# A change to a kernel

A Trainium2 kernel in raw Bass. Each change is traced through the code before it is run; then its result is given, and at the end why.

## The inputs

From the reference program:

~~~python
D_MODEL = 1024
BATCH = 1
SEQ = 1024
DEPTH = 2
CHUNK = 64
N_EVEN = (DEPTH + 1) // 2
N_ODD = DEPTH // 2
RMS_EPS = 1e-6
L2_EPS = 1e-6
F32 = jnp.float32
BRANCH_WIDTH = D_MODEL // 2
MIX_WIDTH = 2 * BRANCH_WIDTH
GDN_HEAD_DIM = 128
GDN_HEADS = BRANCH_WIDTH // GDN_HEAD_DIM
GDN_CONV = 4
SWA_HEAD_DIM = 64
SWA_Q_HEADS = BRANCH_WIDTH // SWA_HEAD_DIM
SWA_KV_HEADS = SWA_Q_HEADS // 4
SWA_KV_WIDTH = SWA_KV_HEADS * SWA_HEAD_DIM
SWA_WINDOW = 128
SWA_WINDOW_CHUNKS = SWA_WINDOW // CHUNK
REL_BUCKETS = 32
REL_MAX_DIST = SWA_WINDOW
S5_GROUP = 16
S5_GROUPS = BRANCH_WIDTH // S5_GROUP
S5_STATE = 64
RWKV_HEAD_DIM = 64
RWKV_HEADS = BRANCH_WIDTH // RWKV_HEAD_DIM
RWKV_DECAY_LORA = 64
RWKV_A_LORA = 64
RWKV_GN_EPS = 64e-5
RWKV_SHIFT_WIDTH = 3 * BRANCH_WIDTH + RWKV_DECAY_LORA + RWKV_A_LORA
EVEN_SIZES = (3 * BRANCH_WIDTH, GDN_HEADS, GDN_HEADS, BRANCH_WIDTH, BRANCH_WIDTH, SWA_KV_WIDTH, SWA_KV_WIDTH, BRANCH_WIDTH)
EVEN_COLS = sum(EVEN_SIZES)
~~~

The reference program's inputs, by name, type and shape:

~~~text
x: float32 [1, 1024, 1024]
even_norm: float32 [1, 1024]
even_w_in: float32 [1, 1024, 3336]
gdn_conv_w: float32 [1, 4, 1536]
gdn_a_log: float32 [1, 4]
gdn_dt_bias: float32 [1, 4]
gdn_out_norm: float32 [1, 128]
swa_q_norm: float32 [1, 64]
swa_k_norm: float32 [1, 64]
swa_sinks: float32 [1, 8]
even_w_out: float32 [1, 1024, 1024]
rel_bias: float32 [32, 8]
odd_norm: float32 [1, 1024]
odd_w_in: float32 [1, 1024, 3200]
s5_lambda_re: float32 [1, 32, 64]
s5_lambda_im: float32 [1, 32, 64]
s5_log_step: float32 [1, 32]
s5_b_re: float32 [1, 32, 64, 16]
s5_b_im: float32 [1, 32, 64, 16]
s5_c_re: float32 [1, 32, 16, 64]
s5_c_im: float32 [1, 32, 16, 64]
s5_d: float32 [1, 512]
s5_w_glu: float32 [1, 512, 1024]
rwkv_mu: float32 [1, 1664]
rwkv_w0: float32 [1, 512]
rwkv_w2: float32 [1, 64, 512]
rwkv_a0: float32 [1, 512]
rwkv_a2: float32 [1, 64, 512]
rwkv_k_k: float32 [1, 512]
rwkv_k_a: float32 [1, 512]
rwkv_r_k: float32 [1, 8, 64]
rwkv_ln_w: float32 [1, 512]
rwkv_ln_b: float32 [1, 512]
odd_w_out: float32 [1, 1024, 1024]
~~~

## The kernel

This version passes the check below. Parts that the changes do not touch are left out, as marked.

~~~python
from contextlib import ExitStack
import math
import numpy as np
import concourse.bass as bass
from concourse import mybir
F32 = mybir.dt.float32
F32R = mybir.dt.float32r
I32 = mybir.dt.int32
ALU = mybir.AluOpType
ACT = mybir.ActivationFunctionType
AX = mybir.AxisListType.X
D, T, P = 1024, 1024, 128
KT = D // P
NT = T // P
W = D // 2
WB = W // P
# ... lines 17 to 57 left out
    for at, n, scale, eps in ((0, 8, 1, 64 * RMS_EPS), (8, 2, 1 / 64, RMS_EPS), (10, 4, 128, 128 * L2_EPS), (14, 4, 1, L2_EPS)):
# ... lines 59 to 68 left out
class Core:
    def __init__(self, nc, ctx):
        self.nc, self.ctx = nc, ctx
        self.taken = []
        self.output_stored = [nc.alloc_semaphore(name=f"output_stored{i}") for i in range(3)]
        ctx.enter_context(nc.allow_non_contiguous_dma(reason="per-channel vectors"))
        self.base = -(-nc.sbuf_base // 64) * 64
# ... lines 76 to 101 left out
    def at(self, col, shape, rows=(0, P)):
        n = int(np.prod(shape))
        (lo, area), = [(lo, area) for lo, hi, area in self.areas if lo <= col and col + n <= hi]
        v = area[rows[0]:rows[1], col - lo:col - lo + n]
        if len(shape) == 1:
            return v
        names = "abcd"[:len(shape)]
        return v.rearrange(f"p ({' '.join(names)}) -> p {' '.join(names)}", **{x: s for x, s in zip(names[1:], shape[1:])})
# ... lines 110 to 113 left out
A_BIG = 4224
A_F = [20608 + 4096 * i for i in range(7)]
# ... lines 116 to 133 left out
def norm_transpose(co, tag, src, gain, ahead, first=None, kept=None, stored=()):
# ... lines 135 to 147 left out
    gained, summed, squared, rooted, inverted, scaled, turned, gained_x, high, low_even, low_odd, one_hot = (
# ... lines 149 to 252 left out
def project_ahead(co, tag, w, blocks, small=None):
    co.weights_in = [co.sem(f"{tag}_w{i}") for i in range(3)]
    co.small_in = co.sem(f"{tag}_small_in")
    loads = [(weight_slot(co, n), w[:, blocks[n][0]:blocks[n][0] + P].rearrange("(k p) n -> p k n", p=P), co.weights_in[n]) for n in range(3)]
# ... lines 257 to 278 left out
def side_by_side(co, *programs):
    of = lambda name: [program[name] for program in programs if name in program]
    with co.nc.Block() as block:
        @block.sync
        def _(sp):
            in_turn(sp, *of("sync"))
        @block.tensor
        def _(pe):
            in_turn(pe, *of("tensor"))
        @block.gpsimd
        def _(pool):
            in_turn(pool, *of("gpsimd"))
        @block.scalar
        def _(act):
            in_turn(act, *of("scalar"))
        @block.vector
        def _(dve):
            in_turn(dve, *of("vector"))
    for program in programs:
        co.release(program.get("old", ()))
# ... lines 299 to 305 left out
def project(co, tag, w, blocks, conv_w=None, small=None, mu=None, also=None, beside=None, glu=None):
# ... lines 307 to 322 left out
    cw_in, high, low, multiplied, evacuated, convolved, tanhed, finished, pads, dch = (
# ... lines 324 to 347 left out
    co.u_spilled, co.finished, co.small_out = spilled, finished, small_out
    co.convolved = convolved
    tmp_of = lambda n: tmp[0 if n in glu_no else post_no.get(n, 0) % 2]
    with nc.Block() as block:
# ... lines 352 to 373 left out
        def _(pe):
# ... lines 375 to 382 left out
            for n in range(NB):
# ... lines 384 to 388 left out
                pe.wait_ge(low, n + 1)
                if n >= 2 and n - 2 in evac_no:
                    pe.wait_ge(evacuated, evac_no[n - 2] + 1)
                if n in glu_no:
# ... lines 393 to 399 left out
                    if glu_no[n] == 0:
                        pe.wait_ge(glu["low"], WB)
# ... lines 402 to 422 left out
        def _(pool):
# ... lines 424 to 429 left out
            for n in range(NB):
                aside.upto(n - 0.5)
                pool.wait_ge(high, n + 1)
                nc.gpsimd.tensor_tensor(wl[n % 2], wr[n % NW], wh[n % 2].bitcast(F32), ALU.subtract).then_inc(low, 1)
# ... lines 434 to 436 left out
        def _(act):
            def high_part(n):
# ... lines 439 to 441 left out
                nc.scalar.activation(wh[n % 2], wr[n % NW], ACT.Copy).then_inc(high, 1)
# ... lines 443 to 464 left out
            for n, (col, kind, dst) in enumerate(blocks):
# ... lines 466 to 494 left out
                if n in post_no and n not in glu_no:
# ... lines 496 to 501 left out
                    nc.scalar.activation(t_, dst if kind == "conv" else out, ACT.Tanh).then_inc(tanhed, 1)
# ... lines 503 to 511 left out
        def _(dve):
# ... lines 513 to 522 left out
            for n, (col, kind, dst) in enumerate(blocks):
# ... lines 524 to 529 left out
                if kind == "shift":
                    link(nc.vector.tensor_tensor(dst, x[:, 3:3 + T], x[:, 4:4 + T], ALU.subtract))
                    nc.vector.scalar_tensor_tensor(dst, dst, mus[:, c:c + 1], x[:, 4:4 + T], ALU.mult, ALU.add).then_inc(convolved, 1)
                if kind == "conv":
# ... lines 534 to 536 left out
                    nc.vector.scalar_tensor_tensor(dst, x[:, 1:1 + T], cw[:, c, 0:1], dst, ALU.mult, ALU.add).then_inc(convolved, 1)
# ... lines 538 to 553 left out
def norm_blocks(co, tag, items, params, fetch=(), ahead=(), late=None, expand=None):
    nc = co.nc
    old = co.old_sems() if late is not None else []
    R, Q = 32, T // 4
    sq = [co.at(A_T + 1024 * i, (T,)) for i in range(3)]
    rows = co.at(A_T + 2048, (Q,))
    high, low = co.row_parts
# ... lines 561 to 566 left out
    paired, squared, summed, rooted, inverted, high_r, low_r, spread, normed, gated, fetched = (co.sem(f"{tag}_{x}") for x in (
# ... lines 568 to 570 left out
    gates = [n for n, item in enumerate(items) if item[3] is not None]
    with nc.Block() as block:
        if fetch or ahead:
            @block.sync
            def _(sp):
                for dst, src, sem in ahead:
                    sp.dma_start(dst, src).then_inc(sem, 16)
                if late is not None:
                    sp.dma_start(*late).then_inc(late_in, 16)
                for dst, src in fetch:
                    sp.dma_start(dst, src).then_inc(fetched, 16)
                if fetch:
                    sp.wait_ge(fetched, 16 * len(fetch))
        @block.scalar
        def _(act):
            for n, item in enumerate(items):
# ... lines 587 to 590 left out
                nc.scalar.activation(sq[n % 3], item[0], ACT.Square).then_inc(squared, 1)
# ... lines 592 to 594 left out
            for q, (_, of) in enumerate(quarters):
                nc.scalar.activation(high[:, of], rows, ACT.Copy, scale=own_quarter[:, q:q + 1]).then_inc(high_r, 1)
        @block.gpsimd
        def _(pool):
            for n in gates:
                pool.wait_ge(squared, n + 1)
# ... lines 601 to 603 left out
        def _(pe):
            for n, item in enumerate(items):
                pe.wait_ge(squared, n + 1)
# ... lines 607 to 623 left out
        def _(dve):
# ... lines 625 to 630 left out
            for q, (_, of) in enumerate(quarters):
                dve.wait_ge(high_r, q + 1)
                nc.vector.scalar_tensor_tensor(low[:, of], rows, own_quarter[:, q:q + 1], high[:, of].bitcast(F32), ALU.mult, ALU.subtract).then_inc(low_r, 1)
            for n, (x, group, gain, gate) in enumerate(items):
                dve.wait_ge(spread, n + 1)
                if gate is not None:
                    dve.wait_ge(gated, gates.index(n) + 1)
# ... lines 638 to 643 left out
    rows = slice(32 * b, 32 * b + 32)
    return nc.scalar.activation(dst[rows, first:first + 4, :], store[rows, first:first + 4, 32 * b:32 * b + 32], ACT.Copy)
def invert(co, tag, store, at, first_bank=0, four=False, pace=lambda t: t, paces={}, ready=None, free=None):
# ... lines 647 to 658 left out
    cleared, chain, x_ready, v_ready, zeroed, x_placed, v_placed, y_made, y_out, z_made, x10_out, z_out, yy_made, yy_out, zz_made, zz_out = (
        co.sem(f"{tag}_{x}") for x in ("cleared", "chain", "x_ready", "v_ready", "zeroed", "x_placed", "v_placed", "y_made", "y_out", "z_made",
                                       "x10_out", "z_out", "yy_made", "yy_out", "zz_made", "zz_out"))
    pace_of = lambda name: paces.get(name, pace)
    def gpsimd(pool):
# ... lines 664 to 667 left out
        nc.gpsimd.memset(v, 0.0).then_inc(cleared, 1)
        pool.wait_ge(cleared, 1)
        nc.gpsimd.memset(strided(v, 0, (B + 1, B)), 1.0).then_inc(cleared, 1)
# ... lines 671 to 673 left out
    def vector(dve):
# ... lines 675 to 678 left out
        if ready is not None:
            dve.wait_ge(*ready)
        link(nc.vector.transpose(strided(ub, 0, (1, B), (B, B)), strided(dc, 0, (1, B), (B, M))))
        dve.wait_ge(cleared, 2)
# ... lines 683 to 725 left out
    def scalar(act):
# ... lines 727 to 732 left out
        for h in range(2):
# ... lines 734 to 737 left out
            copy(ym[quarter[1], ms, :], bank(quarter[1], pair[h][0], 32), -1.0).then_inc(y_out, 1)
            copy(ym[quarter[3], ms, :], bank(quarter[3], pair[h][1], 32), -1.0).then_inc(y_out, 1)
# ... lines 740 to 747 left out
    def tensor(pe):
# ... lines 749 to 765 left out
        for h in range(2):
            yield step(35 + 2 * h)
            pe.wait_ge(x_ready, 1)
            if h and not four:
                pe.wait_ge(y_out, 2)
# ... lines 771 to 775 left out
        for h in range(2):
            yield step(40 + 3 * h)
            pe.wait_ge(v_ready, 1)
            pe.wait_ge(y_out, 4)
# ... lines 780 to 810 left out
    return dict(gpsimd=gpsimd, vector=vector, scalar=scalar, tensor=tensor, finished=finished, made=((zz_made, 4), (zz_out, 4)))
# ... lines 812 to 831 left out
def gdn_front(co, a_log, dt_bias):
# ... lines 833 to 848 left out
    rows = co.at(A_F[3] + 3072, (Q,))
    high, low = (co.rounded(f"k_rows_{n}", A_F[3] + 1024 * i, (T,)) for i, n in enumerate(("hi", "lo")))
# ... lines 851 to 859 left out
    loaded, on_act, on_dve, on_pe, squared, summed, rooted, inverted, high_r, low_r, spread, normed, cumulated, products, decayed, n_made, clipped, sliced, rowed, headed, dch = (
        co.sem(f"gdf_{x}") for x in ("loaded", "on_act", "on_dve", "on_pe", "squared", "summed", "rooted", "inverted", "high_r", "low_r", "spread", "normed",
                                     "cumulated", "products", "decayed", "n_made", "clipped", "sliced", "rowed", "headed", "dch"))
    co.n_sliced, co.n_made = sliced, n_made
# ... lines 864 to 867 left out
    def scalar(act):
        def square(n):
# ... lines 870 to 872 left out
            nc.scalar.activation(sq[n % 3], k[:, n, :], ACT.Square).then_inc(squared, 1)
# ... lines 874 to 899 left out
        for q, (_, of) in enumerate(quarters):
            nc.scalar.activation(high[:, of], rows, ACT.Copy, scale=own_quarter[:, q:q + 1]).then_inc(high_r, 1)
# ... lines 902 to 920 left out
    def tensor(pe):
        for n in range(HG):
            yield n + 2
            pe.wait_ge(squared, n + 1)
# ... lines 925 to 964 left out
    def vector(dve):
# ... lines 966 to 991 left out
        for q, (_, of) in enumerate(quarters):
            dve.wait_ge(high_r, q + 1)
            nc.vector.scalar_tensor_tensor(low[:, of], rows, own_quarter[:, q:q + 1], high[:, of].bitcast(F32), ALU.mult, ALU.subtract).then_inc(low_r, 1)
# ... lines 995 to 1010 left out
    return dict(sync=sync, scalar=scalar, tensor=tensor, vector=vector)
# ... lines 1012 to 1020 left out
    VN, R, S = co.at(G + 5120, (HG, P)), co.at(A_BIG + 15552, (HG, P)), co.at(A_T + 3072, (HG, P))
# ... lines 1022 to 1154 left out
    return dict(gpsimd=gpsimd, tensor=tensor, vector=vector, scalar=scalar)
def bias_beside(co, rel_bias, early):
# ... lines 1157 to 1160 left out
    co.skew = nc.dram_tensor("bias_by_query", (heads, 64 * 192), F32, kind="Internal").ap()
    tabled, hotted, tabulated, skewed = (co.sem(f"bias_{x}") for x in ("tabled", "hotted", "tabulated", "skewed"))
    def sync(sp):
        yield 3
        sp.dma_start(rb, rel_bias).then_inc(tabled, 16)
        loads = early(sp)
        due = next(loads)
        while due <= 6:
            yield due
            due = next(loads)
# ... lines 1171 to 1177 left out
        yield from loads
# ... lines 1179 to 1186 left out
    return dict(sync=sync, tensor=tensor, vector=vector)
# ... lines 1188 to 1193 left out
def swa_attend(co, sinks, zb, ahead):
# ... lines 1195 to 1207 left out
    scored, added, maxed, inverted, powered, normed, turned, pt_out, mixed, gated, dch = (
        co.sem(f"swa_{x}") for x in ("scored", "added", "maxed", "inverted", "powered", "normed", "turned", "pt_out", "mixed", "gated", "dch"))
# ... lines 1210 to 1212 left out
    def sync(sp):
# ... lines 1214 to 1222 left out
        for to, src, sem in ahead:
# ... lines 1224 to 1232 left out
    def tensor(pe):
# ... lines 1234 to 1238 left out
        for n in range(-1, steps + 1):
            if n >= 1:
# ... lines 1241 to 1251 left out
                last.then_inc(mixed, 1)
# ... lines 1253 to 1279 left out
    def vector(dve):
# ... lines 1281 to 1291 left out
        for n in range(-1, steps + 1):
            if n >= 1:
                yield 10 * n + 1
                dve.wait_ge(mixed, n)
# ... lines 1296 to 1320 left out
    def scalar(act):
# ... lines 1322 to 1327 left out
        for n in range(-1, steps):
# ... lines 1329 to 1332 left out
                nc.scalar.activation(es[i], es[i], ACT.Exp).then_inc(powered, 1)
                for m in range(C * WB):
                    nc.scalar.activation(sc[i][:, m, :], sc[i][:, m, :], ACT.Exp, bias=nm[i][:, m:m + 1], accum_out=sm[i][:, m:m + 1]).then_inc(powered, 1)
            if n >= 0:
                yield 10 * n + 7
                if n >= 2:
                    act.wait_ge(mixed, n - 1)
                for c in range(C):
                    act.wait_ge(turned, C * n + c + 1)
# ... lines 1342 to 1348 stand in the diff
    here = A_F[4]
    sq = [co.at(here + 1024 * i, (T,)) for i in range(N)]
    high, low = (co.rounded(f"eo_rows_{n}", here + 2048 + 1024 * i, (T,)) for i, n in enumerate(("hi", "lo")))
    rows = co.at(here, (Q,))
    scale, eps = (co.at(A_CST + C_PARAM + 2 + i, (1,)) for i in range(2))
    own_quarter = co.at(A_CST + C_QUARTER, (4,))
    quarters = [(slice(32 * q, 32 * q + 32), slice(Q * q, Q * q + Q)) for q in range(4)]
    squared, summed, rooted, inverted, high_r, low_r, spread, gated = (
        co.sem(f"eo_{n}") for n in ("squared", "summed", "rooted", "inverted", "high_r", "low_r", "spread", "gated"))
    normed = co.sem("eo_normed")
    def scalar(act):
        yield 1
        for n in range(N):
            nc.scalar.activation(sq[n], x[n], ACT.Square).then_inc(squared, 1)
# ... lines 1363 to 1367 left out
        for q, (_, of) in enumerate(quarters):
            nc.scalar.activation(high[:, of], rows, ACT.Copy, scale=own_quarter[:, q:q + 1]).then_inc(high_r, 1)
    def tensor(pe):
        yield 4
        for n in range(N):
            pe.wait_ge(squared, n + 1)
# ... lines 1374 to 1376 left out
        for n in range(N):
            yield 10.95 + 0.1 * n
            pe.wait_ge(low_r, 4)
            for h in range(2):
# ... lines 1381 to 1384 left out
                nc.tensor.matmul(co.ps[:, 6 + h, :], spreader, low[:, hs], start=True, stop=False)
                nc.tensor.matmul(co.ps[:, 6 + h, :], spreader, high[:, hs], start=False, stop=True).then_inc(spread, 1)
    def vector(dve):
        yield 3
        for n in range(2):
            dve.wait_ge(squared, n + 1)
# ... lines 1391 to 1396 left out
        for q, (_, of) in enumerate(quarters):
            dve.wait_ge(high_r, q + 1)
            nc.vector.scalar_tensor_tensor(low[:, of], rows, own_quarter[:, q:q + 1], high[:, of].bitcast(F32), ALU.mult, ALU.subtract).then_inc(low_r, 1)
        for n in range(2, N):
            dve.wait_ge(squared, n + 1)
            nc.vector.tensor_tensor(x[n], x[n], gate[n], ALU.mult).then_inc(gated, 1)
        yield 12
        for n in range(N):
            dve.wait_ge(gated, n + 1)
            for h in range(2):
                hs = slice(512 * h, 512 * h + 512)
# ... lines 1408 to 1414 stand in the diff
        mh[:len(split[0])], ml[:len(split[1])] = split
    split = len(split[0]) if split else 0
    wh, wl = co.xt
    wr = [co.at(w_at + 1024 * i, (D,)) for i in range(3)]
    rr = [co.at(A_T + 1024 * i, (D,)) for i in range(3)]
    w_rows = [slice(row, row + P) for row in rows]
    loaded = fetched or [co.sem(f"{tag}_w{i}") for i in range(3)]
    resin = [co.sem(f"{tag}_r{i}") for i in range(3)]
# ... lines 1423 to 1435 stand in the diff
        for k in range(KT):
# ... lines 1437 to 1442 stand in the diff
            sp.dma_start(wr[k % 3], w[w_rows[k], :]).then_inc(loaded[k % 3], 16)
            if k < 6 + split:
                sp.dma_start(rr[k - 3 - split], res[(k - 3 - split) * P:(k - 2 - split) * P, :]).then_inc(resin[k - 3 - split], 16)
        for t in range(NT):
            sp.wait_ge(added, t + 1)
            sp.dma_start(dst[t * P:(t + 1) * P, :], to[t]).then_inc(stored[t % 3], 16)
            if t + 3 < NT:
                if not keep:
                    sp.wait_ge(stored[t % 3], 16 * (t // 3 + 1))
                sp.dma_start(rr[t % 3], res[(t + 3) * P:(t + 4) * P, :]).then_inc(resin[t % 3], 16)
        if not keep:
            for i in range(3):
# ... lines 1455 to 1461 stand in the diff
                act.wait_ge(*ready[k])
            nc.scalar.activation(mh[k], mixed[k], ACT.Copy).then_inc(high_m, 1)
            act.wait_ge(loaded[k % 3], 16 * (k // 3 + 1))
            nc.scalar.activation(wh[:, slots[k], :], wr[k % 3], ACT.Copy).then_inc(high_w, 1)
        if keep:
            yield base + 40
            for t in range(NT - 1):
                act.wait_ge(added, t + 1)
                if t:
                    act.wait_ge(summed, t)
                nc.scalar.activation(junk, keep[t], ACT.Square, accum_out=ss[:, t:t + 1]).then_inc(summed, 1)
                act.wait_ge(squared, t + 1)
                nc.scalar.activation(sd[:, t:t + 1], ss[:, t:t + 1], ACT.Sqrt).then_inc(rooted, 1)
    def tensor(pe):
        def products(t, k):
            ts_ = slice(t * P, (t + 1) * P)
            for h in range(2):
                hs = slice(h * 512, (h + 1) * 512)
                last = three_passes(nc, co.ps[:, 2 * (t % 4) + h, :], (mh[k][:, ts_], ml[k][:, ts_]), (wh[:, slots[k], hs], wl[:, slots[k], hs]), k == 0, k == KT - 1)
# ... lines 1481 to 1497 stand in the diff
            pe.wait_ge(added, t - 3)
            for k in range(KT):
# ... lines 1500 to 1506 stand in the diff
            nc.vector.tensor_tensor(wl[:, slots[k], :], wr[k % 3], wh[:, slots[k], :].bitcast(F32), ALU.subtract).then_inc(low_w, 1)
        yield base + 40
        for t in range(NT):
            dve.wait_ge(multiplied, t + 1)
            dve.wait_ge(resin[t % 3], 16 * (t // 3 + 1))
            nc.vector.tensor_tensor(to[t], rr[t % 3], co.ps[:, 2 * (t % 4):2 * (t % 4) + 2, :].rearrange("p b n -> p (b n)"), ALU.add).then_inc(added, 1)
            if keep and t < NT - 1:
                dve.wait_ge(summed, t + 1)
                nc.vector.tensor_scalar(ss[:, t:t + 1], ss[:, t:t + 1], 1.0 / D, RMS_EPS, ALU.mult, ALU.add).then_inc(squared, 1)
                dve.wait_ge(rooted, t + 1)
                nc.vector.reciprocal(rs[:, t:t + 1], sd[:, t:t + 1]).then_inc(rated, 1)
    return dict(sync=sync, scalar=scalar, tensor=tensor, vector=vector)
def start(co):
    nc = co.nc
    co.constants_in, co.identity_in, set_ = co.sem("constants"), co.sem("identity"), co.sem("epsilons")
    co.xt = [co.rounded(f"xt_{n}", A_BIG + 8192 * i, (KT, T)) for i, n in enumerate(("hi", "lo"))]
    co.w_parts = [[co.rounded(f"w_{n}{i}", A_F[5] + 3072 + 2048 * m + 1024 * i, (KT, P)) for i in range(2)] for m, n in enumerate(("hi", "lo"))]
    co.small_parts = co.rounded("wsmall_parts", A_EARLY, (KT, 16))
    co.chunk_r = co.rounded("one_chunk", A_MISC + 992, (NT,))
    co.gc_rows = co.rounded("gc_rows", A_MISC + 864, (P,))
    co.gc_by_head = co.rounded("gc_by_head", A_BIG + 7744, (HG, P))
    co.row_parts = [co.rounded(f"rows_{n}", A_T + 1024 * i, (T,)) for i, n in enumerate(("hi", "lo"))]
    co.row_parts_big = [co.rounded(f"rows_big_{n}", A_BIG + 1024 * i, (T,)) for i, n in enumerate(("hi", "lo"))]
    co.row_parts_out = [co.rounded(f"rows_out_{n}", A_F[6] + 1024 * i, (T,)) for i, n in enumerate(("hi", "lo"))]
    co.two_pairs_r = co.rounded("two_pairs", A_T + 3632, (2, P))
    co.hot_r = co.rounded("one_hot", A_MISC + 832, (32,))
    co.pairs_r = co.rounded("pairs", A_T + 3072, (5, P))
    co.eps_at = {RMS_EPS: A_MISC + 568, GN_EPS: A_MISC + 569, 128 * L2_EPS: A_MISC + 570, 64 * RMS_EPS: A_MISC + 571}
# ... lines 1535 to 1539 left out
def even_layer(co, a, cst, x, dst):
# ... lines 1541 to 1547 left out
    zg = nc.dram_tensor("even_gates", (2 * WB, P, T), F32, kind="Internal").ap()
    blocks += [(EVEN["za"] + P * b, "gate", zg[b]) for b in range(WB)]
    blocks += [(EVEN["zb"] + P * b, "gate", zg[WB + b]) for b in range(WB)]
    kvb = nc.dram_tensor("even_keys", (2, P, T), F32, kind="Internal").ap()
# ... lines 1552 to 1554 left out
    qn, kn, on = (co.at(A_MISC + 560 + i, (1,)) for i in range(3))
# ... lines 1556 to 1563 left out
    norm_blocks(co, "eq", [(x_, 64, qn, None) for x_ in qb] + [(kb, 64, kn, None)] + [(x_, 128, 1.0, None) for x_ in q], 0, late=(kb, kvb[0]), expand=(co.gc_by_head, co.gc_rows),
                fetch=[(vb, kvb[1])] + [(zb[b], zg[WB + b]) for b in range(WB)] + [(za[b], zg[b]) for b in range(WB)])
    w_in = [co.sem(f"eout_w{k}", kept=True) for k in range(3)]
    w_ahead = [(co.at(A_F[3] + 1024 * k, (D,)), a["even_w_out"][0][W + k * P:W + (k + 1) * P, :], sem) for k, sem in enumerate(w_in)]
    side_by_side(co, swa_attend(co, a["swa_sinks"][0], co.at(A_F[6], (WB, T)), w_ahead), gdn_state(co))
    kept = [co.at(A_F[4 if t < 4 else 3] + 1024 * (t % 4), (D,)) for t in range(NT)]
    out_stored = [co.sem(f"eout_stored{i}", kept=True) for i in range(3)]
    cleared = clearing(co, at=100)
    normed, delta_normed = delta_norm(co, v, on, za)
    side_by_side(co, cleared, normed,
                 project_out(co, "eout", a["even_w_out"][0], zb + v, [A_F[0] + 1024 * k for k in range(KT)], [A_F[6] + 1024 * k for k in range(WB)] + [A_F[2] + 1024 * k for k in range(WB)],
                             x, dst, out_stored, NORM_PACES, {WB + b: (delta_normed, 2 * b + 2) for b in range(WB)}, (delta_normed, 2 * WB), A_F[3],
                             rows=[(W + k * P) % D for k in range(KT)], early=WB, fetched=w_in, keep=kept))
    return dict(kept=kept, stored=[(out_stored[i], 16 * len(range(i, NT, 3))) for i in range(3)])
SG, SP, SCH, SC8 = 32, 64, 16, 8
# ... lines 1579 to 1603 left out
        self.before = [[whole[:, 0:2, :], whole[:, 2:4, :]], half]
# ... lines 1605 to 1623 left out
    co.s5_loaded, co.b_in, co.d_in = (co.sem(f"s5_{x}", kept=True) for x in ("loaded", "b_in", "d_in"))
# ... lines 1625 to 1638 left out
    co.c_in = co.sem("s5_c_in")
    return [(co.s5.cnat[i][:, :, d, :], a[f"s5_c_{name}"][0].rearrange("g c p -> (g c) p").rearrange("(n q) p -> q n p", q=P), co.c_in)
            for i, name in enumerate(("re", "im")) for d in range(2)]
def s5_beside(co, a, u5, y5, ahead):
# ... lines 1643 to 1648 left out
    co.r7_loads = 16 * len(ahead)
    (step_out, rates, grown, angles, turned_angles, c_turned, c_taken, bp_made, ck_made, bp_turned, bp_taken, zeroed, k_made, k_out, placed,
     fed, scanned, made, y_out, cubed, tanhed, gelu, high, low, dch, ahead_in) = (co.sem(f"s5_{x}") for x in (
         "step_out", "rates", "grown", "angles", "turned_angles", "c_turned", "c_taken", "bp_made", "ck_made", "bp_turned", "bp_taken",
         "zeroed", "k_made", "k_out", "placed", "fed", "scanned", "made", "y_out", "cubed", "tanhed", "gelu", "high", "low", "dch", "ahead_in"))
    gelu_in, u_in, y_stored = ([co.sem(f"s5_{x}{b}") for b in range(WB)] for x in ("gelu_in", "u_in", "y_stored"))
    co.r7_loaded = ahead_in
    wide = lambda x, n: x.rearrange("p a (o c) -> p a o c", o=1).to_broadcast([P, NPAIR, n, SCH])
    deep = lambda x, n: x.rearrange("p a (k o) -> p a k o", o=1).to_broadcast([P, NPAIR, n, SCH])
    def sync(sp):
# ... lines 1659 to 1674 left out
        sp.wait_ge(made, 8)
# ... lines 1676 to 1680 left out
        for dst, src in ahead:
            sp.dma_start(dst, src).then_inc(ahead_in, 16)
        yield 29
        sp.wait_ge(ahead_in, 16 * len(ahead))
# ... lines 1685 to 1689 left out
    def scalar(act):
# ... lines 1691 to 1715 left out
        def store_y(b):
            us = s.us[b % 2].rearrange("p (m g) t -> p m g t", g=2)
            for g in range(2):
                act.wait_ge(made, 2 * b + g + 1)
                nc.scalar.activation(us[:, :, g, :], co.ps[:, 4 + g, :].rearrange("p (m t) -> p m t", m=4), ACT.Copy).then_inc(y_out, 1)
            act.wait_ge(y_out, 2 * b + 2)
# ... lines 1722 to 1726 left out
        def high_of(b):
            act.wait_ge(gelu, b + 1)
            nc.scalar.activation(s.y_high[b], s.y[b], ACT.Copy).then_inc(high, 1)
# ... lines 1730 to 1757 left out
    def tensor(pe):
# ... lines 1759 to 1771 left out
        def kernels(b):
# ... lines 1773 to 1777 left out
            if b >= 2:
                pe.wait_ge(y_out, 2 * (b - 1))
# ... lines 1780 to 1795 left out
        def outputs(b):
# ... lines 1797 to 1799 left out
            if b == WB - 1:
                pe.wait_ge(y_out, 2 * b)
# ... lines 1802 to 1805 left out
            for m in range(4):
                for i in range(2):
                    for g in range(2):
                        rows = slice(64 * g, 64 * g + 64)
                        last = nc.tensor.matmul(out(g, m), s.ck[i][rows, 4 * b + m, 1:9, :].rearrange("p k c -> p (k c)"), s.before[i][m // 2][rows, m % 2, :], start=False, stop=m == 3 and i == 1)
                        if m == 3 and i == 1:
                            last.then_inc(made, 1)
# ... lines 1813 to 1840 left out
    def vector(dve):
# ... lines 1842 to 1903 left out
        for at, powers in ((4, (1, 2, 4)), (5, (8, 16)), (6, (32,)), (7, (64,))):
# ... lines 1905 to 1917 left out
        def scan(b):
# ... lines 1919 to 1927 left out
            for m in range(4):
                keep = mag8[:, 4 * b + m:4 * b + m + 1].to_broadcast([P, P])
# ... lines 1930 to 1935 left out
            if b:
                dve.wait_ge(made, 2 * b)
# ... lines 1938 to 1957 left out
        def low_of(b):
            dve.wait_ge(high, b + 1)
            tt(s.y_low[b], s.y[b], s.y_high[b].bitcast(F32), ALU.subtract).then_inc(low, 1)
# ... lines 1961 to 1983 left out
    return dict(sync=sync, gpsimd=gpsimd, scalar=scalar, tensor=tensor, vector=vector), dict(x=(s.y_high, s.y_low), low=low)
# ... lines 1985 to 2016 left out
def clearing(co, at=-2, done=None):
    old = co.old_sems() if done is None else co.done_sems(*done)
    def gpsimd(pool):
        yield at
        co.clear(pool, old)
    return dict(gpsimd=gpsimd, old=old)
def beside_preparation(d):
    return dict(
# ... lines 2025 to 2027 left out
        vector=dict(start=0, scan=(d, d + 6), centre=(d + 2, d + 8), keys=(d + 4, d + 10), root=d + 12, low=d + 13.5, decay=(d + 15, d + 18.5), normal=(d + 16.5, d + 17.5),
                    second=(d + 22, d + 25), late=(d + 23.5, d + 26.5), kept=lambda c: d + 30.5 + c))
BESIDE_GLU = dict(
# ... lines 2031 to 2033 left out
    vector=dict(start=24, scan=(24.75, 25.5), centre=(25, 25.5), keys=(25, 25.5), root=25.75, low=26, decay=(26, 27), normal=(26.75, 26.75),
                second=(27, 27.5), late=(27, 27.5), kept=lambda c: 29))
def r7_prepare(co, x, paces):
# ... lines 2037 to 2050 left out
    rows = co.at(A_T + 3336, (Q,))
    high, low = x.row_parts
# ... lines 2053 to 2057 left out
    def tensor(pe):
        at = paces["tensor"]
        for j in range(2):
# ... lines 2061 to 2069 left out
            for h in range(2):
                for part in range(2):
                    rows_ = slice(64 * part, 64 * part + 64)
                    last = nc.tensor.matmul(banks(2 * j + part)[:, h, :], x.w2a2[rows_, cols], x.wa[rows_, h * 512:(h + 1) * 512], start=True, stop=True)
                    if h:
                        last.then_inc(made, 1)
        yield at["sums"]
        pe.wait_ge(tanhed, 2 if half else 3)
        for j in range(2):
            pe.wait_ge(squared, j + 1)
# ... lines 2080 to 2117 left out
    def scalar(act):
        at = paces["scalar"]
# ... lines 2120 to 2126 left out
        for j in range(2):
            yield at["gates"][j]
            for part, (out, bias) in enumerate(((x.lw[j], "w0"), (x.b[:, j, :], "a0"))):
                act.wait_ge(made, 2 * j + part + 1)
# ... lines 2131 to 2134 left out
            nc.scalar.activation(x.b[:, j, :], x.b[:, j, :], ACT.Copy, bias=0.5, scale=0.5).then_inc(mixed, 1)
            act.wait_ge(mixed, 2 * j + 1)
            nc.scalar.activation(x.late[j], x.b[:, j, :], ACT.Identity, bias=c_("omka", j), scale=c_("k_a", j)).then_inc(mixed, 1)
            nc.scalar.activation(x.kk[:, j, :], x.k[:, j, :], ACT.Copy, scale=c_("k_k", j)).then_inc(kk_raw, 1)
            nc.scalar.activation(sq[j], x.k[:, j, :], ACT.Square, scale=c_("k_k", j)).then_inc(squared, 1)
# ... lines 2140 to 2142 left out
        for j in range(2):
            if j:
                yield at["high"]
                act.wait_ge(inverted, 1)
                for q, (_, of) in enumerate(quarters):
                    nc.scalar.activation(high[:, of], rows, ACT.Copy, scale=own_quarter[:, q:q + 1]).then_inc(high_r, 1)
# ... lines 2149 to 2163 left out
        at = paces["gpsimd"]
# ... lines 2165 to 2184 left out
    def vector(dve):
        link = Chain(dve, dch)
        tt, ts = nc.vector.tensor_tensor, nc.vector.tensor_scalar
        at = paces["vector"]
# ... lines 2189 to 2200 left out
        for j in range(2):
# ... lines 2202 to 2212 left out
            dve.wait_ge(squared, j + 1)
            dve.wait_ge(mixed, 2 * j + 2)
# ... lines 2215 to 2236 left out
        for q, (_, of) in enumerate(quarters):
            dve.wait_ge(high_r, q + 1)
            nc.vector.scalar_tensor_tensor(low[:, of], rows, own_quarter[:, q:q + 1], high[:, of].bitcast(F32), ALU.mult, ALU.subtract).then_inc(low_r, 1)
# ... lines 2240 to 2263 left out
    return dict(tensor=tensor, scalar=scalar, gpsimd=gpsimd, vector=vector)
def r7_state_sems(co):
    return {y: co.sem(f"r7s_{y}") for y in ("zeroed", "turned", "tok_out", "pairs_made", "kept", "rs", "r_out", "solved", "sa_out", "ys", "y_out", "grown", "added", "updated", "squared")}
def r7_state(co, x, base, sems, ready=()):
# ... lines 2268 to 2273 left out
    S = co.at(A_T + 2048 + 256 * half, (2, P))
    zeroed, turned, tok_out, pairs_made, kept, rs, r_out, solved, sa_out, ys, y_out, grown, added, updated, squared = sems.values()
# ... lines 2276 to 2285 left out
    def tensor(pe):
# ... lines 2287 to 2318 left out
        for c in range(NT):
# ... lines 2320 to 2340 left out
            if c == 0:
                for inverse in ready:
                    pe.wait_ge(*inverse)
# ... lines 2344 to 2351 left out
            if N or c:
                pe.wait_ge(y_out, N + c)
# ... lines 2354 to 2373 left out
    def vector(dve):
        def keep(c, j):
# ... lines 2376 to 2380 left out
        yield base - 7 if half else -1
        keep(0, 0)
        yield base - 4 if half else -1
        keep(0, 1)
        for c in range(NT):
            yield base + 10 * c + 1
# ... lines 2387 to 2390 left out
            if c + 1 < NT:
                yield base + 10 * c + 3
                keep(c + 1, 0)
                yield base + 10 * c + 6
                keep(c + 1, 1)
            if c + 1 == NT:
                break
            yield base + 10 * c + 7
# ... lines 2399 to 2404 left out
    def scalar(act):
# ... lines 2406 to 2410 left out
        yield base - 8 if half else -1
        take(0, 0)
        yield base - 5 if half else -1
        take(0, 1)
        for c in range(NT):
            if c + 1 < NT:
                yield base + 10 * c + 2
                take(c + 1, 0)
            yield base + 10 * c + 4
# ... lines 2420 to 2423 left out
            if c + 1 < NT:
                yield base + 10 * c + 5
                take(c + 1, 1)
            yield base + 10 * c + 8
            act.wait_ge(ys, N + c + 1)
            nc.scalar.activation(x.ysq[:, :, c * P:(c + 1) * P], out, ACT.Square).then_inc(squared, 1)
            nc.scalar.activation(x.kk[:, :, c * P:(c + 1) * P], out, ACT.Copy).then_inc(y_out, 1)
    return dict(gpsimd=gpsimd, tensor=tensor, vector=vector, scalar=scalar)
def gates_of(co, gates, base, free):
    gates_in = co.sem("r7_gates_in")
    def sync(sp):
        yield base
        sp.wait_ge(*free)
        for half in range(2):
            x = R7(co, half)
            for j in range(2):
                sp.dma_start(x.zd[:, j, :], gates[WB + x.b0 + j]).then_inc(gates_in, 16)
        sp.wait_ge(gates_in, 16 * 4)
    co.gates_in = gates_in
    return dict(sync=sync)
def r7_finish(co, x, gated, first_bank, pace, after=None):
    nc = co.nc
    half, Q = x.half, T // 4
    rows = co.at(A_T + 3336, (Q,))
    high, low = x.finish_rows
# ... lines 2449 to 2454 left out
    co.finish_done, co.finish_scaled, co.finish_summed = done, scaled, summed
    def tensor(pe):
        yield pace(0)
        if after is not None:
            pe.wait_ge(*after)
# ... lines 2460 to 2463 left out
        for j in range(2):
# ... lines 2465 to 2468 left out
            for h in range(2):
                hs = slice(512 * h, 512 * h + 512)
                nc.tensor.matmul(spread_to[:, h, :], pairs[:, j, :], low[:, hs], start=True, stop=False)
                last = nc.tensor.matmul(spread_to[:, h, :], pairs[:, j, :], high[:, hs], start=False, stop=True)
            last.then_inc(spread, 1)
    def scalar(act):
# ... lines 2475 to 2479 left out
        for q, (_, of) in enumerate(quarters):
            nc.scalar.activation(high[:, of], rows, ACT.Copy, scale=own_quarter[:, q:q + 1]).then_inc(high_r, 1)
    def vector(dve):
# ... lines 2483 to 2488 left out
        for q, (_, of) in enumerate(quarters):
            dve.wait_ge(high_r, q + 1)
            nc.vector.scalar_tensor_tensor(low[:, of], rows, own_quarter[:, q:q + 1], high[:, of].bitcast(F32), ALU.mult, ALU.subtract).then_inc(low_r, 1)
        for j in range(2):
# ... lines 2493 to 2501 left out
            if gated is not None:
                dve.wait_ge(*gated)
            nc.vector.tensor_tensor(x.r[:, j, :], x.zd[:, j, :], y, ALU.mult).then_inc(done, 1)
    return dict(vector=vector, scalar=scalar, tensor=tensor)
def split_ahead(co, w, rows, mixed, mh, ml, wr, loads, loaded, base):
    nc = co.nc
    wh, wl = co.xt
    done, summed = co.finish_done, co.finish_summed
    high_m, low_m, high_w, low_w, fetched = (co.sem(f"oa_{x}") for x in ("high_m", "low_m", "high_w", "low_w", "fetched"))
    N = len(mixed)
    def sync(sp):
        yield base + 1
        sp.wait_ge(summed, 1)
        for k, sem in enumerate(loaded):
            sp.dma_start(wr[k], w[rows[k]:rows[k] + P, :]).then_inc(sem, 16)
        for dst, src in loads:
            sp.dma_start(dst, src).then_inc(fetched, 16)
        sp.wait_ge(fetched, 16 * len(loads))
    def scalar(act):
        for k in range(N):
            yield base + 72.5 + 3 * k
            act.wait_ge(done, k + 1)
            nc.scalar.activation(mh[k], mixed[k], ACT.Copy).then_inc(high_m, 1)
            yield base + 74.5 + 3 * k
            act.wait_ge(loaded[k], 16)
            nc.scalar.activation(wh[:, k, :], wr[k], ACT.Copy).then_inc(high_w, 1)
    def vector(dve):
        for k in range(N):
            yield base + 73.2 + 3 * k
            dve.wait_ge(high_m, k + 1)
            nc.vector.tensor_tensor(ml[k], mixed[k], mh[k].bitcast(F32), ALU.subtract).then_inc(low_m, 1)
# ... lines 2533 to 2539 stand in the diff
    y5 = nc.dram_tensor("y_by_chunk", (W, SC8, P), F32, kind="Internal").ap()
    zg = nc.dram_tensor("odd_gates", (2 * WB, P, T), F32, kind="Internal").ap()
    oc = nc.dram_tensor("s5_out", (WB, P, T), F32, kind="Internal").ap()
    r, k, v, zc = ([co.at(A_F[i] + T * b, (T,)) for b in range(WB)] for i in (1, 2, 3, 0))
    at = lambda name, b: ODD[name] + P * b
    blocks = [(at("u", b), "turned", u5[b * P:(b + 1) * P, :, :].rearrange("p j c -> p (j c)")) for b in range(WB)]
    blocks += [(at("zc", b), "turned_gate", zg[b]) for b in range(WB)] + [(at("zd", b), "gate", zg[WB + b]) for b in range(WB)]
    blocks += [(at("r", b), "shift", r[b]) for b in range(WB)] + [(ODD["wa"], "shift", co.at(A_F[4], (T,)))]
    first, second = R7(co, 0), R7(co, 1)
    blocks += [(at("k", b), "shift", k[b]) for b in range(WB)] + [(at("v", b), "shift", (v[:3] + [second.v3_made])[b]) for b in range(WB)]
    blocks += [(P * b, "glu", oc[b]) for b in range(WB)]
    first_load = len(co.taken)
    loads = project_ahead(co, "op", a["odd_w_in"][0], blocks) + s5_ahead(co, a)
    last_load = len(co.taken)
    norm_transpose(co, "on", x, a["odd_norm"][0], loads, **tiles)
    cleared = clearing(co, at=2.5, done=(first_load, last_load))
    s5, gelu = s5_beside(co, a, u5, y5, r7_ahead(co, a))
    project(co, "op", a["odd_w_in"][0], blocks, mu=a["rwkv_mu"][0], beside=together(s5, r7_prepare(co, first, BESIDE_GLU), cleared),
            glu=dict(w=a["s5_w_glu"][0], gate=zg, x=gelu["x"], low=gelu["low"]))
    co.release(cleared["old"])
    side_by_side(co, clearing(co, at=4), invert(co, "ri0", first.n_st, R7_INVERT[0]), r7_prepare(co, second, beside_preparation(33)))
    w_out = a["odd_w_out"][0]
    rows = [W, W + P, 0, P, 2 * P, 3 * P, W + 2 * P, W + 3 * P]
    s5_out = [co.at(A_F[4] + 3072, (T,)), co.at(A_BIG + 14336, (T,)), co.at(A_BIG + 15360, (T,)), zc[3]]
    mixed = r[:2] + s5_out + r[2:]
    high_at = [A_F[2] + 1024 * k for k in range(KT)]
    low_at = [A_F[1], A_F[1] + 1024] + [A_F[0] + 1024 * k for k in range(4)] + [A_F[1] + 2048, A_F[1] + 3072]
    high, low = ([co.rounded(f"oa_m{n}{k}", at[k], (T,)) for k in range(2)] for n, at in (("h", high_at), ("l", low_at)))
    w_in = [co.sem(f"oout_w{k}", kept=True) for k in range(3)]
    cleared = clearing(co, at=4)
    inverse = invert(co, "ri1", second.n_st, R7_INVERT[1], pace=lambda t: 1.4 * t)
    sems = r7_state_sems(co)
# ... lines 2572 to 2584 stand in the diff
          "rwkv_a2", "rwkv_k_k", "rwkv_k_a", "rwkv_r_k", "rwkv_ln_w", "rwkv_ln_b", "odd_w_out"]
def build(nc, a, cst, out):
    with ExitStack() as ctx:
        co = Core(nc, ctx)
        h = nc.dram_tensor("h_between_layers", (T, D), F32, kind="Internal").ap()
        start(co)
        tiles = even_layer(co, a, cst, a["x"][0], h)
        odd_layer(co, a, h, out[0], tiles)
def kernel(**inputs):
# ... lines 2594 to 2600 left out
    out = nc.dram_tensor("out", (1, T, D), F32, kind="ExternalOutput").ap()
# ... lines 2602 to 2604 left out
~~~

## The check

Each version is built for the chip and then run in the instruction-level simulator with its race detector on. The run must end, and the outputs must be finite and agree with the reference within bounds. A version can fail by a data race, a semaphore race, a deadlock, NaN or inf, wrong values, a read of memory that it has not written, or a refusal by the build. The simulator fills memory that was never written with NaN and refuses most reads of bytes that still belong to an earlier tile.

## Change 1, to the kernel above

~~~diff
--- before.py
+++ after.py
@@ -1342,7 +1342,7 @@
                     nc.scalar.activation(pt[n % 2][:, WB * c:WB * c + WB, :], banks[:, WB * c:WB * c + WB, :], ACT.Copy).then_inc(pt_out, 1)
     return dict(sync=sync, gpsimd=gpsimd, tensor=tensor, vector=vector, scalar=scalar)
 NORM_PACES = dict(scalar=(0, 0.5, 4, 7), tensor=(3, 8, 10, 11), vector=(1, 2, 5, 7))
-FINISH_PACES = dict(scalar=(0, 0, 0.2, 2.7, 5, 7), tensor=(0.1, 1, 4.5, 7, 8, 9), vector=(0, 0, 0.7, 3, 6.6, 9.6))
+FINISH_PACES = dict(scalar=(0, 0, 0.2, 2.7, 5, 7), tensor=(0.1, 0.11, 4.5, 7, 8, 9), vector=(0, 0, 0.7, 3, 6.6, 9.6))
 def delta_norm(co, x, gain, gate):
     nc = co.nc
     Q, N = T // 4, WB
@@ -1408,7 +1408,7 @@
                 dve.wait_ge(spread, 2 * n + h + 1)
                 nc.vector.scalar_tensor_tensor(x[n][:, hs], x[n][:, hs], gain, co.ps[:, 6 + h, :], ALU.mult, ALU.mult).then_inc(normed, 1)
     return dict(scalar=scalar, tensor=tensor, vector=vector), normed
-def project_out(co, tag, w, mixed, hi_at, lo_at, res, dst, stored, paces, ready, freed, w_at, rows, early, fetched=False, fetch={}, keep=None, split=(), slots=range(KT)):
+def project_out(co, tag, w, mixed, hi_at, lo_at, res, dst, stored, paces, ready, freed, w_at, rows, early, fetched=False, fetch={}, keep=None, split=(), slots=range(KT), begin=0, split_made=(), banks_free=None):
     nc = co.nc
     mh, ml = ([co.rounded(f"{tag}_{n}{k}", at[k], (T,)) for k in range(KT)] for n, at in (("mh", hi_at), ("ml", lo_at)))
     if split:
@@ -1423,13 +1423,15 @@
     mixed_in = {k: co.sem(f"{tag}_mixed_in{k}") for k in fetch}
     high_w, high_m, low_w, low_m, multiplied, added = (
         co.sem(f"{tag}_{x}") for x in ("high_w", "high_m", "low_w", "low_m", "multiplied", "added"))
-    base = 20
+    base = begin + 20
     to = keep or [rr[t % 3] for t in range(NT)]
     junk = co.at(A_F[5] + 3072, (D,))
     ss, sd, rs = (co.at(A_MISC + 8 + 8 * i, (NT,)) for i in range(3))
     summed, squared, rooted, rated = (co.sem(f"{tag}_{x}") for x in ("summed", "squared", "rooted", "rated"))
     def sync(sp):
-        yield 0
+        yield begin
+        if banks_free is not None:
+            sp.wait_ge(*banks_free)
         if not fetched:
             for k in range(3):
                 sp.dma_start(wr[k], w[w_rows[k], :]).then_inc(loaded[k], 16)
@@ -1437,6 +1439,8 @@
             if k in fetch:
                 sp.dma_start(*fetch[k]).then_inc(mixed_in[k], 16)
             if 3 <= k < 3 + split:
+                if split_made:
+                    sp.wait_ge(split_made[1], k - 2)
                 sp.dma_start(wr[k % 3], w[w_rows[k], :]).then_inc(loaded[k % 3], 16)
         for k in range(3 + split, KT):
             sp.wait_ge(low_w, k - 2 - split)
@@ -1455,7 +1459,7 @@
                 sp.wait_ge(stored[i], 16 * len(range(i, NT, 3)))
     def scalar(act):
         for k in range(split, KT):
-            yield paces["scalar"][k] if k < early else base + k
+            yield begin + paces["scalar"][k] if k < early else base + k
             if k in fetch:
                 act.wait_ge(mixed_in[k], 16)
             if k in ready:
@@ -1481,17 +1485,22 @@
             if k == KT - 1:
                 last.then_inc(multiplied, 1)
         for k in range(KT):
-            yield paces["tensor"][k] if k < early else base + 2 + k
+            yield begin + paces["tensor"][k] if k < early else base + 2 + k
             if k == early:
                 pe.wait_ge(*freed)
                 for k_ in range(early):
                     products(3, k_)
+            if k < split and split_made:
+                pe.wait_ge(split_made[0], k + 1)
+                pe.wait_ge(split_made[1], k + 1)
             if k >= split:
                 pe.wait_ge(low_m, k + 1 - split)
                 pe.wait_ge(low_w, k + 1 - split)
             for t in range(3 if k < early else 4):
                 if t and k < early:
-                    yield paces["tensor"][k] + 0.1 * t
+                    yield begin + paces["tensor"][k] + 0.1 * t
+                if k == 0 and t == 2 and banks_free is not None:
+                    pe.wait_ge(*banks_free)
                 products(t, k)
         yield base + 40
         for t in range(4, NT):
@@ -1500,7 +1509,7 @@
                 products(t, k)
     def vector(dve):
         for k in range(split, KT):
-            yield paces["vector"][k] if k < early else base + k
+            yield begin + paces["vector"][k] if k < early else base + k
             dve.wait_ge(high_m, k + 1 - split)
             nc.vector.tensor_tensor(ml[k], mixed[k], mh[k].bitcast(F32), ALU.subtract).then_inc(low_m, 1)
             dve.wait_ge(high_w, k + 1 - split)
@@ -2533,7 +2542,7 @@
             yield base + 75 + 3 * k
             dve.wait_ge(high_w, k + 1)
             nc.vector.tensor_tensor(wl[:, k, :], wr[k], wh[:, k, :].bitcast(F32), ALU.subtract).then_inc(low_w, 1)
-    return dict(sync=sync, scalar=scalar, vector=vector)
+    return dict(sync=sync, scalar=scalar, vector=vector, made=(low_m, low_w), fetched=(fetched, 16 * len(loads)))
 def odd_layer(co, a, x, dst, tiles):
     nc = co.nc
     u5 = nc.dram_tensor("u_by_chunk", (W, SC8, P), F32, kind="Internal").ap()
@@ -2572,13 +2581,13 @@
     state, next_state = r7_state(co, first, 0, sems), r7_state(co, second, 80, sems, inverse["made"])
     gates = gates_of(co, zg, 80, inverse["made"][0])
     finish = r7_finish(co, first, (co.gates_in, 64), 0, lambda t: 85 + 3.4 * t, after=(sems["squared"], NT))
-    side_by_side(co, cleared, state, inverse, gates, next_state, finish,
-                 split_ahead(co, w_out, rows, r[:2], high, low, [co.at(A_F[4] + 1024 * i, (D,)) for i in range(3)], [(s5_out[b], oc[b]) for b in range(1)], w_in, 80))
-    cleared, finish = clearing(co, at=100), r7_finish(co, second, None, 6, lambda t: t)
-    side_by_side(co, cleared, finish,
+    ahead = split_ahead(co, w_out, rows, r[:2], high, low, [co.at(A_F[4] + 1024 * i, (D,)) for i in range(3)], [(s5_out[b], oc[b]) for b in range(1)], w_in, 80)
+    last_finish = r7_finish(co, second, None, 6, lambda t: 160 + max(t, 0.15), after=(sems["squared"], 2 * NT))
+    side_by_side(co, cleared, state, inverse, gates, next_state, finish, ahead, last_finish,
                  project_out(co, "oout", w_out, mixed, high_at, low_at, x, dst,
-                             co.output_stored, FINISH_PACES, {6 + j: (co.finish_done, j + 1) for j in range(2)}, (co.finish_scaled, 2), A_F[4],
-                             rows=rows, early=6, fetched=w_in, fetch={2 + b: (s5_out[b], oc[b]) for b in range(1, WB)}, split=(high, low), slots=(0, 1, 2, 3, 6, 7, 4, 5)))
+                             co.output_stored, FINISH_PACES, {2: ahead["fetched"], 6: (co.finish_done, 1), 7: (co.finish_done, 2)}, (co.finish_scaled, 2), A_F[4],
+                             rows=rows, early=6, fetched=w_in, fetch={2 + b: (s5_out[b], oc[b]) for b in range(1, WB)}, split=(high, low), slots=(0, 1, 2, 3, 6, 7, 4, 5),
+                             begin=160, split_made=ahead["made"], banks_free=(sems["y_out"], 2 * NT)))
 INPUTS = ["x", "even_norm", "even_w_in", "gdn_conv_w", "gdn_a_log", "gdn_dt_bias", "gdn_out_norm", "swa_q_norm", "swa_k_norm",
           "swa_sinks", "even_w_out", "rel_bias", "odd_norm", "odd_w_in", "s5_lambda_re", "s5_lambda_im", "s5_log_step",
           "s5_b_re", "s5_b_im", "s5_c_re", "s5_c_im", "s5_d", "s5_w_glu", "rwkv_mu", "rwkv_w0", "rwkv_w2", "rwkv_a0",
~~~

### Trace

1. Diff in order.
- `FINISH_PACES` tensor entry 1 goes from 1 to 0.11.
- `project_out` gains `begin`, `split_made`, `banks_free`; `base` becomes `begin + 20`, and early paces shift by `begin`.
- `sync` may wait `banks_free` before anything else, and waits `split_made[1]` before refilling `wr[0]` and `wr[1]`.
- `tensor` waits both `split_made` semaphores for k < 2, and `banks_free` at k = 0, t = 2.
- `split_ahead` also returns `made` and `fetched`.
- `odd_layer` folds two blocks into one. The second clearing goes; the second finish gets `after=(squared, 2 * NT)` and pace 160 + max(t, 0.15); `ready` gains entry 2.

2. Names bound at construction. `split_ahead` reads `co.finish_done` and `co.finish_summed` when called; `r7_finish` overwrites them. `finish` comes first, then `ahead`, then `last_finish`, then `project_out`. So `ahead` holds the first half's pair, while `(co.finish_done, 1)`, `(co.finish_done, 2)` and `(co.finish_scaled, 2)` name the second's. The order is right. The extra keys `made` and `fetched` are ignored by `of(name)`, just as `made` from `invert` is.

3. The lost block barrier: what did it cover? Among other things, it covered the `wr` refills, the split parts, the s5 load, the state's PSUM banks, and SBUF reused by `mh`, `ml`, `wh`, `wl`, `s5_out` and `rr`. Each needs a semaphore now.

4. `wr` refills. At k = 3 SP runs `sp.wait_ge(split_made[1], 1)` and writes `wr[0]`; at k = 4 it waits 2 and writes `wr[1]`. `low_w` 1 and 2 come from the DVE subtraction that reads `wr[0]` and `wr[1]`, which itself waited `high_w`, the ACT read of the same slot. Both readers are finished. k = 5 waits the new `low_w` at 1, the reader of `wr[2]` for k = 2. `loaded[0]` goes from 16 to 32, and ACT at k = 3 waits 16 * 2. The counts agree.

5. Split operands. PE at k = 0 waits `low_m` 1 and `low_w` 1, at k = 1 it waits 2 and 2. Each low part follows a wait on its high part, so `mh`, `ml`, `wh`, `wl` for slots 0 and 1 are all written. `mixed[2]` is `s5_out[0]`, loaded by `split_ahead`; `ready` 2 is `(fetched, 16)` with one load, so ACT waits for the full count. Its DVE reader follows through `high_m`. `mixed[3..5]` have their own `mixed_in` semaphores.

6. When does the state end? With base 80, c = 7, the last ACT turn is at 158: it waits `ys` 16, squares (`squared` 16), then copies to `x.kk` (`y_out` 16). The two states share `sems`, eight increments of `squared` and `y_out` each, so 2 * NT = 16 is met only when all are in.

7. PE order near 160: products(0,0) at 160.1, second finish at 160.15, products(1,0) at 160.2, then the `y_out` wait and products(2,0) at 160.3. Banks: t = 0 takes 0 and 1, t = 1 takes 2 and 3, t = 2 takes 4 and 5; t = 3 takes 6 and 7, after `freed`. Question: can banks 0 to 3 still be read? The first finish used `first_bank` 0; its last DVE reads of those banks are paced near 112, before the DVE instruction at 153.2 that gives `low_m` 1, and VectorE is a strict FIFO in the Trainium skill's PSUM page. The state's other products at c = 7 must be consumed to form `ys`, though the waits are in left-out lines. Only the `ys` output is still being read by ACT. Its bank number is in left-out lines; the placing of the `y_out` wait before banks 4 and 5 fits it lying there. This place stays partly unseen.

8. The second finish starts on `squared` 16, one instruction before `y_out` 16. If its first matmul read `x.kk`, that would race. Its sums wait for squares, and the printed state writes `x.ysq` before `squared`; the matmul operands themselves are left out. The later DVE readers of y come after `spread`, issued by PE beyond 160.3, where PE has waited `y_out` 16. So the copy is ordered before them by that chain, in the first half by the state's own `pe.wait_ge(y_out, N + c)` at N = 8, c = 0.

9. SBUF reuse by ACT and DVE. ACT writes `mh[2]` at `A_F[2] + 2048` and `wh` slot 2 from 160.2. Were state operands there still being read by PE? ACT has passed `act.wait_ge(ys, N + c + 1)` at 16, so PE has finished the last product. DVE writes `ml[2]` and `wl` slot 2 only after the new `high_m` 1 and `high_w` 1, which follow that ACT turn. The state's DVE reads come before the same waits, which follow `ys` 16, and PE waits for DVE's results before it gives that count.

10. SBUF reuse by DMA. SP waits `y_out` 16 before fetching `s5_out[1..3]` into `A_BIG + 14336`, `A_BIG + 15360` and `A_F[0] + 3072`. That count implies `ys` 16, hence the finished state; the inverse was consumed at c = 0 through `ready`. Against the second finish these writes stood beside it before as well, in the shared second block. `rr` covers `A_T` to `A_T + 3071`, and the rows at `A_T + 3336` lie above it; S for the second half ends at 2560 and is dead. The slots of `wl` under `s5_out[1]` and `s5_out[2]` are 6 and 7, used for k = 4 and k = 5; DVE reads `mixed[3]` and `mixed[4]` earlier, and between each read and its overwrite DVE waits for `scaled` in the second finish; the `high_w` waits order ACT's reads as well.

11. Pace 0.11. After k = 0 reaches 160.3 the generator yields 160.11, 160.21, 160.31. `in_turn` is left out; a merge by least due time resumes it at once. The finish at 160.15 has already issued its first turn, so no PE order inside one program changes.

12. Deadlock? PE at 160.11 needs `low_w` 2, made by DVE at 158 from ACT's 157.5, which needs `done` 2 and the weights. None waits on PE work from 160 on. SP at 160 waits `y_out` 16, with all earlier SP turns independent of it. ACT's 160.2 wait on `fetched` is fed by SP at 81. No cycle closes.

13. Semaphores. The removed clearing only recycled the first block's semaphores; nothing later reuses them. Some 26 more are alive together. The exact sum cannot be formed, but the s5 block lists about 38 of its own beside project and preparation, so a shortage looks unlikely. No wait sees a cleared count: `clearing(co, at=4)` took its old list before these were made.

14. Forecast: the barrier's duties each have a replacing wait. The riskiest access is products(2,0) into banks 4 and 5 against the last `ys` read, closed by `pe.wait_ge(*banks_free)`. The remaining risk is a bank or operand in left-out lines around 160.15, which would be a data race. A pass is expected.

Verdict before the run: it passes the check (chance of passing: 77 in 100).

### Result

The version passed the check. It also gave the right result on a Trainium2 chip.

## Why change 1 passed

A near version failed with a data race:

~~~text
RaceCondition: Single-core race (core 0)
READ(features_51) without proper synchronization with prior op WRITE(features_51) that updates oa_fetched to 16, but this READ only waited on oa_fetched >= 0 since its last clear or decrement (164 increments before that are not counted). The prior op is SDMA packets on HWDGE queue of SP (qSPDynamicHW) engines 0,1,2,3,4,5,6,7,8,9,10,11,12,13,14,15 (#191 on engine 0).
[cut]
~~~

From that version to this one:

~~~diff
--- before.py
+++ after.py
@@ -2543,5 +2543,5 @@
             dve.wait_ge(high_w, k + 1)
             nc.vector.tensor_tensor(wl[:, k, :], wr[k], wh[:, k, :].bitcast(F32), ALU.subtract).then_inc(low_w, 1)
-    return dict(sync=sync, scalar=scalar, vector=vector, made=(low_m, low_w))
+    return dict(sync=sync, scalar=scalar, vector=vector, made=(low_m, low_w), fetched=(fetched, 16 * len(loads)))
 def odd_layer(co, a, x, dst, tiles):
     nc = co.nc
@@ -2586,5 +2586,5 @@
     side_by_side(co, cleared, state, inverse, gates, next_state, finish, ahead, last_finish,
                  project_out(co, "oout", w_out, mixed, high_at, low_at, x, dst,
-                             co.output_stored, FINISH_PACES, {6 + j: (co.finish_done, j + 1) for j in range(2)}, (co.finish_scaled, 2), A_F[4],
+                             co.output_stored, FINISH_PACES, {2: ahead["fetched"], 6: (co.finish_done, 1), 7: (co.finish_done, 2)}, (co.finish_scaled, 2), A_F[4],
                              rows=rows, early=6, fetched=w_in, fetch={2 + b: (s5_out[b], oc[b]) for b in range(1, WB)}, split=(high, low), slots=(0, 1, 2, 3, 6, 7, 4, 5),
                              begin=160, split_made=ahead["made"], banks_free=(sems["y_out"], 2 * NT)))
~~~

With both stages in one `side_by_side`, no block end stands between the load of `s5_out[0]` and its first reader. `split_ahead` loads it on SP and counts `fetched`; `project_out` then reads it as `mixed[2]` on ACT in `nc.scalar.activation(mh[k], mixed[k], ACT.Copy)`. In the passing kernel `sp.wait_ge(fetched, 16 * len(loads))` held SP until the data had landed, and ACT's read stood in the following block. In one block that SP wait holds only SP.

Here `fetched=(fetched, 16 * len(loads))` is handed out and `2: ahead["fetched"]` enters `ready`, so ACT itself runs `act.wait_ge(*ready[k])`. `len(loads)` is 1, so it waits for 16. The near version lacked exactly these two pieces; its entries were only 6 and 7. Its message says a READ waited on `oa_fetched >= 0` where the prior write takes it to 16. The part of the message shown does not name the reader; that ACT copy is the first read of `mixed[2]`, and the repair adds a wait to ACT alone.

The rule is in the message: a read must be synchronized with the DMA write before it. The Trainium skill's DMA page adds that only the full 16 means that all data has landed. Most of the other duties are covered by `split_made`, `banks_free` and the finish's `after`; ACT's and DVE's reuse of SBUF rests on the state's own `ys` wait, as in step 9.

The trace in hindsight. Step 5 decided it: it took `mixed[2]` to the `split_ahead` load and closed it with `ready` 2 at 16, the very wait missing from the near version.

Step 12 says "ACT's 157.5, which needs `done` 2 and the weights". The wait for `done` 2 stands in the turn at 155.5 (80 + 72.5 + 3), and the one at 157.5 itself waits only `loaded[1]` at 16; it follows the earlier turn in ACT's in-order queue, so the step holds.

Steps 7, 8, 11 and 13 rested on left-out lines or guesses: the bank of the `ys` output, the finish's first operands, `in_turn`, and the semaphore total. The pass shows no fault from these in this run, without showing the unseen lines. Step 14 ranked the PSUM access above the load that the near version broke.

To carry over. When two blocks are merged into one, list every DMA whose completion was awaited only by its issuing engine before the block ended, and check that each reader on another engine now waits for that semaphore's full count, itself or through a chain of waits from an engine that did.
